# A change to a kernel

A Trainium2 kernel in Tile for eight cores. Each change is traced through the code before it is run; then its result is given, and at the end why.

## The inputs

From the reference program:

~~~python
D_MODEL = 1024
BATCH = 1
SEQ = 1024
DEPTH = 1
N_MEM = 256
EPS = 1e-6
MLSTM_HEADS = 4
MLSTM_HEAD_DIM = D_MODEL // 4
MLSTM_WIDTH = MLSTM_HEADS * MLSTM_HEAD_DIM
QKV_BLOCK = 4
CONV_WIDTH = 4
CHUNK = 64
ATTN_HEADS = 8
ATTN_HEAD_DIM = D_MODEL // 16
ATTN_WIDTH = ATTN_HEADS * ATTN_HEAD_DIM
ROPE_DIM = ATTN_HEAD_DIM // 4
ROPE_THETA = 500000.0
DILATED_PATTERNS = ((128, 1), (512, 4), (2048, 16))
BAND_BLOCK = 128
XATTN_HEADS = 4
XATTN_HEAD_DIM = D_MODEL // 8
XATTN_WIDTH = XATTN_HEADS * XATTN_HEAD_DIM
MIX_WIDTH = MLSTM_WIDTH + ATTN_WIDTH + XATTN_WIDTH
IN_SIZES = [MLSTM_WIDTH] * 3 + [ATTN_WIDTH] * 4 + [XATTN_WIDTH] * 2
IN_WIDTH = sum(IN_SIZES)
IN_OFFSETS = [int(o) for o in np.cumsum(IN_SIZES)[:-1]]
kernel_name = "hymba_mlstm_dilated_memory_block"
_first_inputs = setup_float32
_narrow_inputs = setup_float32
~~~

The reference program's inputs, by name, type and shape, before any split over the cores:

~~~text
x: bfloat16 [1, 1024, 1024]
mem: bfloat16 [1, 256, 1024]
g_norm: bfloat16 [1, 1024]
w_in: bfloat16 [1, 1024, 6144]
conv_w: bfloat16 [1, 4, 1024]
conv_b: bfloat16 [1, 1024]
w_q_blk: bfloat16 [1, 256, 4, 4]
w_k_blk: bfloat16 [1, 256, 4, 4]
w_v_blk: bfloat16 [1, 256, 4, 4]
w_gate: bfloat16 [1, 3072, 8]
b_gate: bfloat16 [1, 8]
g_head: bfloat16 [1, 1024]
skip: bfloat16 [1, 1024]
g_mem: bfloat16 [1, 1024]
w_mem_kv: bfloat16 [1, 1024, 1024]
w_out: bfloat16 [1, 2048, 1024]
g_final: bfloat16 [1024]
~~~

## The kernel

This version passes the check below. Parts that the changes do not touch are left out, as marked.

~~~python
import math
import numpy as np
import concourse.bass as bass
from concourse import mybir
from concourse.replica_groups import get_cc_xor_peer_info
F32 = mybir.dt.float32
BF16 = mybir.dt.bfloat16
ACT = mybir.ActivationFunctionType
ALU = mybir.AluOpType
AX = mybir.AxisListType
S = 1024
D = 1024
EPS = 1e-6
NEG = -30000.0
def input_shard_spec():
    head = ("core_a", "core_b")
    return {
        "conv_w": (None, None, head),
        "conv_b": (None, head),
        "w_q_blk": (None, head, None, None),
        "w_k_blk": (None, head, None, None),
        "w_v_blk": (None, head, None, None),
        "g_head": (None, head),
        "skip": (None, head),
    }
def _tables():
# ... lines 27 to 42 left out
    rope = np.stack([np.tile(cs, (2, 1)), np.tile(sn, (2, 1))], axis=1)
# ... lines 44 to 69 left out
def kernel(tc, ins, outs):
# ... lines 71 to 91 left out
    POOL = [mybir.EngineType.Pool]
    def route(arm, rank):
        p = get_cc_xor_peer_info(arm.logical, (arm.logical % 8) ^ rank)
        return dict(pid=p.peer_pid, routing_id=p.peer_routing_id, dma_engine_mask=p.peer_dma_mask)
    def arrivals(arm, rank):
        x_ = (arm.logical % 8) ^ rank
        return bin(get_cc_xor_peer_info(arm.logical ^ x_, x_).peer_dma_mask).count("1")
    from contextlib import ExitStack
    with ExitStack() as es:
        cpool = es.enter_context(tc.tile_pool(name="consts", bufs=1))
        big = es.enter_context(tc.tile_pool(name="big", bufs=1))
        wk = es.enter_context(tc.tile_pool(name="work", bufs=2))
        sm = es.enter_context(tc.tile_pool(name="small", bufs=4))
        ps = es.enter_context(tc.tile_pool(name="ps", bufs=4, space=bass.MemoryType.PSUM))
        ps2 = es.enter_context(tc.tile_pool(name="ps2", bufs=2, space=bass.MemoryType.PSUM))
        def after(dma, first):
            tc.add_manual_dep(
                dma.ins, first.ins.name,
                mybir.DependencyInfo(mybir.DependencyClass.Sync, mybir.DependencyReason.DATA),
                reason="bulk loads behind the exchange",
            )
        cb = cpool.tile([128, 292], BF16, name="cb")
        nc.sync.dma_start(out=cb[:], in_=cb_d[:, :])
        cf = cpool.tile([128, 512], F32, name="cf")
        nc.sync.dma_start(out=cf[:], in_=cf_d[:, :])
        vec = cpool.tile([32, 128], BF16, name="vec")
        nc.gpsimd.dma_start(out=vec[0:8, :], in_=ins["g_norm"][0].rearrange("(a b) -> a b", b=128))
        nc.gpsimd.dma_start(out=vec[8:16, :], in_=ins["g_mem"][0].rearrange("(a b) -> a b", b=128))
        nc.gpsimd.dma_start(out=vec[16:24, :], in_=ins["conv_w"][0].rearrange("w (t b) -> (w t) b", b=128))
        nc.gpsimd.dma_start(out=vec[24:26, :], in_=ins["conv_b"][0].rearrange("(t b) -> t b", b=128))
        nc.gpsimd.dma_start(out=vec[26:28, :], in_=ins["g_head"][0].rearrange("(t b) -> t b", b=128))
        nc.gpsimd.dma_start(out=vec[28:30, :], in_=ins["skip"][0].rearrange("(t b) -> t b", b=128))
        blkw = cpool.tile([128, 2, 3, 4], BF16, name="blkw")
        for i, nm in enumerate(("w_q_blk", "w_k_blk", "w_v_blk")):
# ... lines 126 to 128 left out
        for g in range(2):
            t = big.tile([128, 4, D], BF16, name=f"xrow{g}")
            xt += [t[:, j, :] for j in range(4)]
        def xload(lb):
            hh = h if lb < 4 else ho
            nc.sync.dma_start(out=xt[lb], in_=x[bass.ds(hh * 128 + 256 * (lb % 4), 128), :])
        for lb in range(4):
            xload(lb)
        xh = big.tile([16, D], BF16, name="xh")
# ... lines 138 to 140 left out
        def wload(name, offs, eng):
            t = big.tile([128, 8, sum(n for _, n in offs)], BF16, name=name)
            o = 0
            dmas = []
            for src, n in offs:
                dmas.append(
                    eng.dma_start(out=t[:, :, o : o + n], in_=w_in[:, bass.ds(src, n)].rearrange("(k p) c -> p k c", p=128))
                )
                o += n
            return t, dmas
        w_xm, _ = wload("w_xm", [(m * 256, 256)], nc.sync)
        hs_ = cpool.tile([128, 2], F32, name="hs_")
        nc.sync.dma_start(out=hs_[:], in_=hs_d[bass.ds(h, 1), :, :].rearrange("o p c -> p (o c)"))
        eh = cpool.tile([8, 512], F32, name="eh")
        nc.sync.dma_start(out=eh[:], in_=eh_d[bass.ds(h, 1), :, :].rearrange("o p c -> p (o c)"))
        wgt = cpool.tile([128, 3, 2, 8], BF16, name="wgt")
# ... lines 157 to 165 left out
        rope = cpool.tile([128, 2, S], BF16, name="rope")
        nc.sync.dma_start(out=rope[:], in_=rope_d[bass.ds(h, 1), :, :, :].rearrange("o p b c -> p (o b) c"))
        bgb = cpool.tile([128, 2], BF16, name="bgb")
        nc.sync.dma_start(out=bgb[:, 0:1], in_=ins["b_gate"][0][bass.ds(m, 1)].partition_broadcast(128))
        nc.sync.dma_start(out=bgb[:, 1:2], in_=ins["b_gate"][0][bass.ds(m + 4, 1)].partition_broadcast(128))
        amask = cpool.tile([128, S], F32, name="amask")
        nc.sync.dma_start(out=amask[:], in_=amask_d[:, :])
        def late_loads(first):
            dmas = []
            w_x, d = wload("w_x", [(5120 + m * 128, 128), (5632 + m * 128, 128)], nc.sync)
            dmas += d
            memt = big.tile([128, 2, D], BF16, name="memt")
            dmas.append(nc.sync.dma_start(out=memt[:], in_=mem.rearrange("(b p) d -> p b d", p=128)))
            w_kvt = big.tile([128, 8, 256], BF16, name="w_kvt")
            for i in range(2):
                dmas.append(
                    nc.sync.dma_start(
                        out=w_kvt[:, :, 128 * i : 128 * i + 128],
                        in_=w_kv[:, bass.ds(m * 128 + 512 * i, 128)].rearrange("(k p) c -> p k c", p=128),
                    )
                )
            w_o = {}
            for i in (3, 2, 0, 1):
                w_o[i] = big.tile([128, 4, D], BF16, name=f"w_o{i}", **({"tag": f"xrow{i}"} if i < 2 else {}))
# ... lines 190 to 197 left out
            xres = big.tile([128, D], BF16, name="xres")
            dmas.append(nc.sync.dma_start(out=xres[:], in_=x[bass.ds(pid * 128, 128), :]))
            gfin = cpool.tile([128, D], BF16, name="gfin")
            dmas.append(nc.sync.dma_start(out=gfin[:], in_=ins["g_final"][:].partition_broadcast(128)))
            for i, d in enumerate(dmas):
                after(d, first if i < 2 else dmas[i - 2])
            return w_x, memt, w_kvt, w_o, xres, gfin
        ident = cb[:, 0:128]
        perm = cb[:, 128:256]
# ... lines 207 to 211 left out
        mhalf = cpool.tile([128, 8], F32, name="mhalf")
        nc.vector.memset(mhalf[:], -0.5)
        onecol = cpool.tile([128, 8], F32, name="onecol")
        nc.vector.memset(onecol[:], 1.0)
        zcol = cpool.tile([8, 1], F32, name="zcol")
        nc.vector.memset(zcol[:], 0.0)
        pre = cpool.tile([128, 9], F32, name="pre")
        nc.vector.memset(pre[:, 0:1], 0.0)
        carry = cpool.tile([1, 9], F32, name="carry")
        nc.vector.memset(carry[:, 0:1], 0.0)
        def fold_g(wt, n, g, eng):
            for k in range(8):
                eng.tensor_scalar(wt[:, k, 0:n], wt[:, k, 0:n], g[:, k : k + 1], 1.0, ALU.mult, ALU.mult)
        def weave(main, fill):
            owed = 0.0
            for w in main:
                owed += w
                while owed > 0:
                    try:
                        owed -= next(fill)
                    except StopIteration:
                        break
        late = []
        def flush():
            while late:
                late.pop(0)()
        def chain(*gens):
            for g in gens:
                yield from g
        def drain(g):
            for _ in g:
                pass
        def mix(a, b, share):
            owed = 0.0
            for c in a:
                yield c
                owed += c * share + 0.05
                while owed > 0:
                    try:
                        d = next(b)
                    except StopIteration:
                        break
                    owed -= d
                    yield d
            yield from b
        ORDERED = {mybir.EngineType.PE, mybir.EngineType.Activation, mybir.EngineType.DVE}
        es.enter_context(tc.manual_schedule(engines=ORDERED))
        def small_weights():
            for t in range(2):
                pb = ps.tile([128, 3, 128], BF16, tag="mm", name="pb")
# ... lines 262 to 265 left out
            pa = ps.tile([128, 512], F32, tag="mm", name="pa")
# ... lines 267 to 272 left out
            yield 0.5
            nc.scalar.activation(AQ[:].rearrange("p t c -> p (t c)"), pa[:, 0:256], ACT.Copy, scale=0.25 / 16.0)
            for t in range(2):
                for kind in range(2):
# ... lines 277 to 280 left out
        AQ = cpool.tile([128, 2, 128], BF16, name="AQ")
        WG = cpool.tile([128, 2, 2, 16], BF16, name="WG")
        class Rows:
            def __init__(self, src, n, dst):
                self.src, self.n, self.dst = src, n, dst
            def square(self, on_act):
                n = self.n
                self.ss = sm.tile([128, 1], F32, tag="ss", name="ss", bufs=10)
                if on_act:
                    junk = wk.tile([128, D], BF16, tag="P", name="junk")
                    nc.scalar.activation(junk[0:n, :], self.src, ACT.Square, accum_out=self.ss[0:n, :])
                else:
                    junk = wk.tile([128, D], BF16, tag="hs", name="junk", bufs=1)
                    nc.vector.tensor_tensor_reduce(
                        junk[0:n, :], self.src, self.src, 1.0, 0.0, ALU.mult, ALU.add, self.ss[0:n, :]
                    )
            def mean(self):
                n = self.n
                ms = sm.tile([128, 1], F32, tag="ms", name="ms", bufs=10)
                nc.vector.tensor_scalar(ms[0:n, :], self.ss[0:n, :], 1.0 / D, EPS, ALU.mult, ALU.add)
                self.rs = sm.tile([128, 1], F32, tag="rs", name="rs", bufs=10)
                nc.gpsimd.tensor_tensor(self.rs[0:n, :], ms[0:n, :], mhalf[0:n, 0:1], ALU.pow)
            def scale(self):
                n = self.n
                self.xn = wk.tile([128, D], BF16, tag="PT", name="xn", bufs=3)
                nc.vector.tensor_scalar(self.xn[0:n, :], self.src, self.rs[0:n, :], None, ALU.mult)
            def transpose(self):
                n = self.n
                self.pt = ps.tile([128, 8, 128], BF16, tag="mm", name="pt")
                for k in range(8):
                    nc.tensor.transpose(self.pt[:, k, 0:n], self.xn[0:n, 128 * k : 128 * k + 128], ident[0:n, 0:n])
            def store(self, on_act):
                src = self.pt[:, :, 0 : self.n]
                if len(self.dst.shape) == 4:
                    src = src.rearrange("p k (j c) -> p k j c", j=4)
                if on_act:
                    nc.scalar.copy(self.dst, src)
                else:
                    nc.vector.tensor_copy(self.dst, src)
        xT = big.tile([128, 8, 4 * 132 + 512], BF16, name="xT")
# ... lines 321 to 330 left out
        own[1].mean()
        own[0].scale()
        own[0].transpose()
        own[3].square(False)
        own[1].scale()
        own[1].transpose()
        own[2].mean()
        own[3].mean()
        halo.mean()
        own[0].store(True)
        own[2].scale()
        own[2].transpose()
        own[1].store(False)
        halo.scale()
        halo.transpose()
        own[3].scale()
        pv = ps.tile([128, 32], BF16, tag="mm", name="pv")
        nc.tensor.transpose(pv[:, 0:30], vec[0:30, :], ident[0:30, 0:30])
        vv = cpool.tile([128, 32], F32, name="vv")
        nc.vector.tensor_copy(vv[:, 0:30], pv[:, 0:30])
        gn = vv[:, 0:8]
        gm = vv[:, 8:16]
        hb = cpool.tile([128, 2], F32, name="hb")
        gsk = cpool.tile([128, 4], F32, name="gsk")
        nc.vector.tensor_scalar(hb[:], vv[:, 24:26], 0.5, None, ALU.mult)
        nc.vector.tensor_scalar(gsk[:, 0:2], vv[:, 26:28], 0.5, None, ALU.mult)
        nc.vector.tensor_scalar(gsk[:, 2:4], vv[:, 28:30], 0.25, None, ALU.mult)
        fold_g(w_xm, 256, gn, nc.vector)
        halo.store(False)
        own[2].store(True)
# ... lines 361 to 366 left out
        BD = cpool.tile([128, 2, 3, 128], BF16, name="BD")
        BDT = cpool.tile([128, 2, 3, 128], BF16, name="BDT")
        for t in range(2):
            for i in range(3):
                nc.gpsimd.tensor_tensor(
                    BD[:, t, i, :].rearrange("p (n d) -> p n d", d=4),
                    blkw[:, t, i, :].unsqueeze(1).broadcast_to([128, 32, 4]),
# ... lines 374 to 376 left out
        dg = cpool.tile([128, 2, 4, 128], BF16, name="dg")
        for t in range(2):
            for w in range(4):
                nc.gpsimd.tensor_scalar(dg[:, t, w, :], ident, vv[:, 16 + 2 * w + t : 17 + 2 * w + t], 1.0, ALU.mult, ALU.mult)
        smallw = small_weights()
        xm = big.tile([128, 2, 4, 132], BF16, name="xm")
        kvo = big.tile([128, 1024 + 1028], BF16, name="kvo")
        kvr = big.tile([128, 1024 + 1028], BF16, name="kvr")
# ... lines 385 to 389 left out
        for t in range(2):
            for hf in range(2):
                p = ps.tile([128, 2, 132], F32, tag="mm", name="p")
# ... lines 393 to 403 left out
        for t in range(2):
            p = ps.tile([128, 512], F32, tag="mm", name="p")
# ... lines 406 to 410 left out
            u = wk.tile([128, 512], BF16, tag="u", name="u")
            nc.scalar.activation(u[:], p[:], ACT.Tanh, bias=hb[:, t : t + 1], scale=0.5)
            u1 = wk.tile([128, 512], BF16, tag="u1", name="u1")
            nc.vector.tensor_scalar(u1[:], u[:], 1.0, None, ALU.add)
            nc.vector.scalar_tensor_tensor(xco[:, t, :], p[:], vv[:, 24 + t : 25 + t], u1[:], ALU.add, ALU.mult)
            oth[t].scale()
        for g in range(2):
            p = ps.tile([128, 2, 256], F32, tag="mm", name="p")
            for b in range(2):
                for t in range(2):
                    nc.tensor.matmul(
                        p[:, b, 128 * t : 128 * t + 128], xm[:, t, 2 * g + b, 4:132], BD[:, t, 2, :], start=True, stop=True
                    )
            nc.scalar.activation(vmo[:, 2 * g : 2 * g + 2, 0:256], p[:], ACT.Copy, scale=0.5)
        gsend = cpool.tile([16, 512], BF16, name="gsend")
        p = ps.tile([128, 512], F32, tag="mm", name="p")
# ... lines 427 to 437 left out
        grecv = cpool.tile([16, 512], BF16, name="grecv")
# ... lines 439 to 442 left out
        with tc.collective(replica_groups=groups, shared_outs=[kvr[:]], sems=1, stream="p") as cc:
            for arm in tc.SwitchCoreId(POOL, n=128):
                mate = (arm.logical % 8) ^ 1
                cc.remote_dma(kvr[:], kvo[:], remote_sem=cc.sems[0], **route(arm, mate))
                cc.wait_inc(cc.sems[0], arrivals(arm, mate), acquire=[kvr[:]])
        w_x, memt, w_kvt, w_o, xres, gfin = late_loads(gcopy)
        fold_g(w_at, 256, gn, nc.gpsimd)
        fold_g(w_zo, 512, gn, nc.gpsimd)
        qm = big.tile([128, 2, 512], BF16, name="qm")
        def f_q():
            for t in range(2):
                p = ps.tile([128, 512], F32, tag="mm", name="p")
                nc.tensor.matmul(p[:], AQ[:, t, :], xco[:, t, :], start=True, stop=True)
                nc.scalar.copy(qm[:, t, :], p[:])
                yield 0.25
        def f_oth():
            oth[2].scale()
            for j in (1, 2, 3):
                oth[j].transpose()
                if j == 1:
                    oth[3].scale()
                yield 0.5
                oth[j].store(False)
        qk = big.tile([128, S], BF16, name="qk")
        kT = big.tile([64, S], BF16, name="kT")
        va = big.tile([128, 8, 64], BF16, name="va")
        sza = big.tile([128, 8, 64], BF16, name="sza")
        def cols(o, k):
            return xo[:, k, :, 4:132] if o == 0 else xr[:, k, :].rearrange("p (j c) -> p j c", j=4)
        def glob(ap, hh):
            if len(ap.shape) == 2:
                ap = ap.rearrange("p (j b c) -> p j b c", b=2, c=128)
            else:
                ap = ap.rearrange("p (j b) c -> p j b c", b=2)
            return ap[:, :, bass.ds(hh, 1), :].rearrange("p j b c -> p (j b) c")
        qr = [None, None]
        def f_qk(o):
            p = ps.tile([128, 4, 128], F32, tag="mm", name="p")
            for k in range(8):
                nc.tensor.matmul(p[:], w_at[:, k, 0:128], cols(o, k), start=(k == 0), stop=(k == 7))
                if k in (1, 3, 5):
                    yield 0.5
            qr[o] = wk.tile([128, 4, 128], BF16, tag="qr", name="qr")
            nc.scalar.copy(qr[o][:], p[:])
            yield 0.5
        def f_rope():
            for o in range(2):
                sl = slice(512 * o, 512 * o + 512)
                p2 = ps.tile([128, 4, 128], F32, tag="mm", name="p2")
                nc.tensor.matmul(
                    p2[:].rearrange("p j c -> p (j c)"), perm, qr[o][:].rearrange("p j c -> p (j c)"), start=True, stop=True
                )
                t2 = wk.tile([128, 4, 128], BF16, tag="t2", name="t2")
                nc.gpsimd.tensor_tensor(t2[:], qr[o][:], rope[:, 0, sl].rearrange("p (j c) -> p j c", j=4), ALU.mult)
                t1 = wk.tile([128, 4, 128], BF16, tag="t1", name="t1")
                nc.vector.tensor_tensor(t1[:], p2[:], rope[:, 1, sl].rearrange("p (j c) -> p j c", j=4), ALU.mult)
                nc.gpsimd.tensor_tensor(glob(qk[:], h if o == 0 else ho), t1[:], t2[:], ALU.add)
                yield 0.25
            nc.vector.tensor_copy(kT[:], qk[64:128, :])
        def f_v(o):
            for hh in (h if o == 0 else ho,):
                p = ps.tile([128, 4, 128], F32, tag="mm", name="p")
                for b in range(4):
                    for k in range(8):
                        nc.tensor.matmul(
                            p[:, b, :], cols(o, k)[:, b, :], w_at[:, k, 128:256], start=(k == 0), stop=(k == 7)
                        )
                    if b < 3:
                        yield 0.5
                nc.scalar.activation(glob(va[:], hh), p[:, :, 0:64], ACT.Copy, scale=0.5)
                u = wk.tile([128, 4, 64], BF16, tag="u", name="u")
                nc.scalar.activation(u[:], p[:, :, 64:128], ACT.Tanh, scale=0.5)
                flush()
                late.append(
                    lambda hh=hh, u=u, p=p: nc.vector.scalar_tensor_tensor(
                        glob(sza[:], hh), u[:], 1.0, p[:, :, 64:128], ALU.add, ALU.mult
                    )
                )
                yield 0.5
        zm = big.tile([128, 2, 512], BF16, name="zm")
        om = big.tile([128, 4, 256], BF16, name="om")
        sgz = big.tile([128, 2, 2, 512], BF16, name="sgz", tag="w_xm")
        skz = sgz[:, 0, :, :]
        gz = sgz[:, 1, :, :]
        def f_z():
            for t in range(2):
                p = ps.tile([128, 512], F32, tag="mm", name="p")
                for k in range(8):
                    nc.tensor.matmul(
                        p[:].rearrange("p (j c) -> p j c", j=4), w_zo[:, k, 128 * t : 128 * t + 128], cols(0, k),
                        start=(k == 0), stop=(k == 7),
                    )
                    if k == 3:
                        yield 1.0
                nc.gpsimd.tensor_scalar(skz[:, t, :], xco[:, t, :], gsk[:, 2 + t : 3 + t], 1.0, ALU.mult, ALU.mult)
                u = wk.tile([128, 512], BF16, tag="u", name="u")
                nc.scalar.activation(u[:], p[:], ACT.Tanh, scale=0.5)
                flush()
                def silu_z(t=t, u=u, p=p):
                    nc.vector.scalar_tensor_tensor(zm[:, t, :], u[:], 1.0, p[:], ALU.add, ALU.mult)
                    nc.gpsimd.tensor_tensor(skz[:, t, :], skz[:, t, :], zm[:, t, :], ALU.mult)
                    nc.gpsimd.tensor_scalar(gz[:, t, :], zm[:, t, :], gsk[:, t : t + 1], 1.0, ALU.mult, ALU.mult)
                late.append(silu_z)
                yield 1.0
        def f_om():
            for g in range(2):
                p = ps.tile([128, 2, 256], F32, tag="mm", name="p")
                for b in range(2):
                    j = 2 * g + b
                    for k in range(8):
                        nc.tensor.matmul(
                            p[:, b, :], xo[:, k, j, 4:132], w_zo[:, k, 256:512], start=(k == 0), stop=(k == 7)
                        )
                    if b == 0:
                        yield 1.0
                omg = om[:, 2 * g : 2 * g + 2, :]
                nc.scalar.activation(omg, p[:], ACT.Tanh, scale=0.5)
                nc.gpsimd.tensor_scalar(omg, omg, 1.0, 1.0, ALU.add, ALU.mult)
                flush()
                yield 1.0
        al = cpool.tile([128, 3, 4], F32, name="al")
        bb = big.tile([128, 512], F32, name="bb")
        bm = big.tile([128, 4, 128], F32, name="bm")
        em = cpool.tile([128, 4], F32, name="em")
        def g_chain():
            pg = ps.tile([128, 4, 2, 2], F32, tag="mm", name="pg")
# ... lines 569 to 575 left out
            bg = sm.tile([128, 2], F32, tag="bg", name="bg")
            nc.vector.tensor_copy(bg[:], bgb[:])
            fg = sm.tile([128, 8], F32, tag="fg", name="fg")
            nc.vector.tensor_scalar(fg[:], pgv[:, :, 1], bg[:, 1:2], None, ALU.add)
            af = sm.tile([128, 8], F32, tag="af", name="af")
            nc.vector.scalar_tensor_tensor(af[:], fg[:], -1.0, fg[:], ALU.mult, ALU.min)
            ef = sm.tile([128, 8], F32, tag="ef", name="ef")
            nc.scalar.activation(ef[:], af[:], ACT.Exp)
            lnf = sm.tile([128, 8], F32, tag="lnf", name="lnf")
            nc.scalar.activation(lnf[:], ef[:], ACT.Ln, bias=1.0)
            nc.scalar.preload_act_table_set("exp_and_others")
            li = sm.tile([128, 8], F32, tag="li", name="li")
            nc.vector.tensor_scalar(li[:], pgv[:, :, 0], bg[:, 0:1], None, ALU.add)
            lf = sm.tile([128, 8], F32, tag="lf", name="lf")
            nc.vector.scalar_tensor_tensor(lf[:], fg[:], 0.0, lnf[:], ALU.min, ALU.subtract)
            nc.vector.tensor_tensor_scan(pre[:, 1:9], onecol[:], lf[:], 0.0, ALU.mult, ALU.add)
            yield 1.8
            pF = ps.tile([128, 8], F32, tag="mm", name="pF")
            nc.tensor.matmul(pF[:], trif, lf[:], start=True, stop=False)
            nc.tensor.matmul(pF[:], onesf, pre[:, 0:8], start=False, stop=True)
            at = sm.tile([128, 8], F32, tag="at", name="at")
            nc.vector.tensor_tensor(at[:], li[:], pF[:], ALU.subtract)
            Ft = sm.tile([128, 8], F32, tag="Ft", name="Ft")
            nc.vector.tensor_copy(Ft[:], pF[:])
            yield 0.8
            pr = ps.tile([8, 128], F32, tag="mm", name="pr")
            nc.tensor.transpose(pr[:], at[:], identf)
            loc = sm.tile([8, 128], F32, tag="loc", name="loc", bufs=1)
            nc.vector.tensor_tensor_scan(loc[:], zcol[:].broadcast_to([8, 128]), pr[:], 0.0, ALU.max, ALU.max)
            atv = at[:].rearrange("p (j b) -> p j b", b=2)
            nc.vector.tensor_copy(al[:, 0, :], atv[:, :, bass.ds(h, 1)].rearrange("p j b -> p (j b)"))
            nc.vector.tensor_copy(al[:, 1, :], atv[:, :, bass.ds(ho, 1)].rearrange("p j b -> p (j b)"))
            yield 0.9
            pl = ps.tile([1, 8], F32, tag="mm", name="pl")
            nc.tensor.matmul(pl[:], loc[:, 127:128], identf[0:8, 0:8], start=True, stop=True)
            nc.vector.tensor_tensor_scan(carry[:, 1:9], zcol[0:1, :].broadcast_to([1, 8]), pl[:], 0.0, ALU.max, ALU.max)
            nc.vector.tensor_scalar(al[:, 2, :], al[:, 1, :], hs_[:, 1:2], None, ALU.add)
            yield 0.7
            pcol = ps.tile([8, 1], F32, tag="mm", name="pcol")
            nc.tensor.matmul(pcol[:], carry[0:1, 0:8], onesf[0:1, 0:1], start=True, stop=True)
            cmx = sm.tile([8, 128], F32, tag="cmx", name="cmx", bufs=1)
            nc.vector.tensor_tensor(cmx[:], loc[:], pcol[:].broadcast_to([8, 128]), ALU.max)
            yield 0.7
            pb_ = ps.tile([128, 512], F32, tag="mm", name="pb_")
            for j in range(4):
                cs = slice(128 * j, 128 * j + 128)
                nc.tensor.matmul(pb_[:, cs], eh[:, cs], cmx[:], start=True, stop=True)
            pm = ps.tile([128, 8], F32, tag="mm", name="pm")
            nc.tensor.transpose(pm[:], cmx[:], identf[0:8, 0:8])
            nc.scalar.copy(bb[:], pb_[:])
            nc.vector.tensor_tensor(
                bm[:], pb_[:].rearrange("p (j c) -> p j c", j=4), trim.unsqueeze(1).broadcast_to([128, 4, 128]), ALU.add
            )
            mo = sm.tile([128, 8], F32, tag="mo", name="mo")
            nc.vector.tensor_tensor(mo[:], pm[:], Ft[:], ALU.add)
            nc.scalar.activation(
                em[:], mo[:].rearrange("p (j b) -> p j b", b=2)[:, :, bass.ds(h, 1)].rearrange("p j b -> p (j b)"),
                ACT.Exp, scale=-1.0,
            )
            yield 1.2
        WT = big.tile([128, 2, 4, 512], BF16, name="WT")
        def w_chain():
            pend = None
            for o in range(2):
                xk = xco if o == 0 else xcr
                for i in range(4):
                    c0 = 128 * i
                    E_ = wk.tile([128, 512], BF16, tag="E", name="E_", bufs=3)
                    if o == 0:
                        nc.scalar.activation(E_[:, c0 : c0 + 128], bm[:, i, :], ACT.Exp, bias=al[:, 0, i : i + 1])
                    else:
                        nc.scalar.activation(E_[:, c0 : c0 + 128], bb[:, c0 : c0 + 128], ACT.Exp, bias=al[:, 2, i : i + 1])
                    if i < 3:
                        nc.scalar.activation(
                            E_[:, c0 + 128 : 512], bb[:, c0 + 128 : 512], ACT.Exp, bias=al[:, o, i : i + 1]
                        )
                    p = ps.tile([128, 512], F32, tag="mm", name="p")
                    for t in range(2):
                        nc.tensor.matmul(
                            p[:, c0:512], xk[:, t, c0 : c0 + 128], qm[:, t, c0:512], start=(t == 0), stop=(t == 1)
                        )
                    nc.vector.tensor_tensor(WT[:, o, i, c0:512], p[:, c0:512], E_[:, c0:512], ALU.mult)
                    yield 0.5
        yTj = big.tile([128, 4, 2, 128], BF16, name="yTj")
        def h_chain():
            pv4 = ps2.tile([128, 4, 256], F32, tag="big", name="pv4")
            pden = ps.tile([128, 4], F32, tag="mm", name="pden")
            for j in range(4):
                n = 0
                for o in range(2):
                    vk = vmo if o == 0 else vmr
                    for i in range(j + 1):
                        lhs = WT[:, o, i, 128 * j : 128 * j + 128]
                        nc.tensor.matmul(pv4[:, j, :], lhs, vk[:, i, 0:256], start=(n == 0), stop=(n == 2 * j + 1))
                        n += 1
            for j in range(4):
                n = 0
                for o in range(2):
                    vk = vmo if o == 0 else vmr
                    for i in range(j + 1):
                        lhs = WT[:, o, i, 128 * j : 128 * j + 128]
                        nc.tensor.matmul(pden[:, j : j + 1], lhs, vk[:, i, 256:257], start=(n == 0), stop=(n == 2 * j + 1))
                        n += 1
            h0 = wk.tile([128, 4, 256], F32, tag="hs", name="h0", bufs=1)
            hsum = sm.tile([128, 4], F32, tag="hsum", name="hsum")
            for j in range(4):
                nc.vector.tensor_tensor_reduce(
                    h0[:, j, :], pv4[:, j, :], om[:, j, :], 1.0, 0.0, ALU.mult, ALU.add, hsum[:, j : j + 1]
                )
            nm = sm.tile([128, 4], F32, tag="nm", name="nm")
            nc.vector.tensor_scalar(nm[:], hsum[:], -1.0 / 256.0, None, ALU.mult)
            dm = sm.tile([128, 4], F32, tag="dm", name="dm")
            nc.vector.scalar_tensor_tensor(dm[:], pden[:], -1.0, em[:], ALU.mult, ALU.max)
            nc.vector.tensor_tensor(dm[:], pden[:], dm[:], ALU.max)
            rd = sm.tile([128, 4], F32, tag="rd", name="rd")
            nc.vector.reciprocal(rd[:], dm[:])
            yield 0.5
            ssq = sm.tile([128, 4], F32, tag="ssq", name="ssq")
            for j in range(4):
                junk = wk.tile([128, 256], BF16, tag="o1", name="junk")
                nc.scalar.activation(junk[:], h0[:, j, :], ACT.Square, bias=nm[:, j : j + 1], accum_out=ssq[:, j : j + 1])
                yield 0.5
            ve = sm.tile([128, 4], F32, tag="ve", name="ve")
            nc.vector.scalar_tensor_tensor(ve[:], ssq[:], 1.0 / 256.0, rd[:], ALU.mult, ALU.mult)
            nc.vector.tensor_tensor(ve[:], ve[:], rd[:], ALU.mult)
            nc.vector.tensor_scalar(ve[:], ve[:], EPS, None, ALU.add)
            rv = sm.tile([128, 4], F32, tag="rv", name="rv")
            nc.gpsimd.tensor_tensor(rv[:], ve[:], mhalf[:, 0:4], ALU.pow)
            nc.gpsimd.tensor_tensor(rv[:], rv[:], rd[:], ALU.mult)
            nmr = sm.tile([128, 4], F32, tag="nmr", name="nmr")
            nc.gpsimd.tensor_tensor(nmr[:], rv[:], nm[:], ALU.mult)
            hn = wk.tile([128, 4, 256], BF16, tag="hn", name="hn", bufs=1)
            for j in range(4):
                nc.gpsimd.tensor_scalar(hn[:, j, :], h0[:, j, :], rv[:, j : j + 1], nmr[:, j : j + 1], ALU.mult, ALU.add)
            yield 3.5
            for jj in range(2):
                pt = ps.tile([128, 2, 2, 128], BF16, tag="mm", name="pt")
                for j2 in range(2):
                    for t in range(2):
                        nc.tensor.transpose(pt[:, j2, t, :], hn[:, 2 * jj + j2, 128 * t : 128 * t + 128], ident)
                cs = slice(256 * jj, 256 * jj + 256)
                yT = wk.tile([128, 2, 2, 128], BF16, tag="yT", name="yT")
                nc.vector.tensor_tensor(yT[:], pt[:], gz[:, :, cs].rearrange("p t (j c) -> p j t c", j=2), ALU.mult)
                nc.gpsimd.tensor_tensor(
                    yTj[:, 2 * jj : 2 * jj + 2, :, :], yT[:], skz[:, :, cs].rearrange("p t (j c) -> p j t c", j=2), ALU.add
                )
                yield 1.0
        ya = big.tile([128, 8, 64], BF16, name="ya")
        att = {}
        def a_scores(qb):
            L = 128 * (qb + 1)
            pS = ps2.tile([128, S], F32, tag="big", name="pS")
            for c0 in range(0, L, 512):
                n = min(512, L - c0)
                nc.tensor.matmul(
                    pS[:, c0 : c0 + n], qk[0:64, 128 * qb : 128 * qb + 128], kT[:, c0 : c0 + n], start=True, stop=True
                )
            sm_t = wk.tile([128, S], F32, tag="sm_t", name="sm_t")
            mxa = sm.tile([128, 1], F32, tag="mxa", name="mxa")
            nc.vector.tensor_tensor_reduce(
                sm_t[:, 0:L], pS[:, 0:L], amask[:, S - L : S], -0.125, 3.0e38, ALU.add, ALU.min, mxa[:]
            )
            la = sm.tile([128, 1], F32, tag="la", name="la")
            P = wk.tile([128, S], BF16, tag="P", name="P")
            nc.scalar.activation(P[:, 0:L], sm_t[:, 0:L], ACT.Exp, bias=mxa[:], scale=-1.0, accum_out=la[:])
            att[qb] = [P, la]
        def a_transpose(qb):
            P, la = att[qb]
            rla = sm.tile([128, 1], F32, tag="rla", name="rla")
            nc.vector.reciprocal(rla[:], la[:])
            pt = ps.tile([128, 8, 128], BF16, tag="mm", name="pt")
            for b in range(qb + 1):
                nc.tensor.transpose(pt[:, b, :], P[:, 128 * b : 128 * b + 128], ident)
            PT = wk.tile([128, 8, 128], BF16, tag="PT", name="PT", bufs=3)
            nc.scalar.copy(PT[:, 0 : qb + 1, :], pt[:, 0 : qb + 1, :])
            att[qb] = [PT, rla]
        def a_out(qb):
            PT, rla = att[qb]
            po = ps.tile([128, 64], F32, tag="mm", name="po")
            for b in range(qb + 1):
                nc.tensor.matmul(po[:], PT[:, b, :], va[:, b, :], start=(b == 0), stop=(b == qb))
            nc.vector.scalar_tensor_tensor(ya[:, qb, :], po[:], rla[:], sza[:, qb, :], ALU.mult, ALU.mult)
        def f_att():
            for i in range(10):
                if i < 8:
                    a_scores(i)
                    yield 0.07 * (i + 1)
                if 1 <= i < 9:
                    a_transpose(i - 1)
                    yield 0.07 * i
                if i >= 2:
                    a_out(i - 2)
                    yield 0.04 * (i - 1)
        mT = big.tile([128, 8, 256], BF16, name="mT")
        kx = big.tile([128, 256], BF16, name="kx")
        vx = big.tile([128, 2, 128], BF16, name="vx")
        qx = big.tile([128, 512], BF16, name="qx")
        szx = big.tile([128, 512], BF16, name="szx")
        yx = big.tile([128, 512], BF16, name="yx")
        px = big.tile([128, 4, 256], BF16, name="px")
        pxT = big.tile([128, 2, 512], BF16, name="pxT")
        memrows = [Rows(memt[:, b, :], 128, mT[:, :, 128 * b : 128 * b + 128]) for b in range(2)]
        def mem_norm():
            for r in memrows:
                r.square(True)
            for r in memrows:
                r.mean()
        def f_x1():
            mem_norm()
            fold_g(w_kvt, 256, gm, nc.vector)
            yield 0.0
            for r in memrows:
                r.scale()
            for r in memrows:
                r.transpose()
                r.store(False)
                yield 0.5
            p = ps.tile([128, 512], F32, tag="mm", name="p")
            for k in range(8):
                nc.tensor.matmul(p[:, 0:256], w_kvt[:, k, 0:128], mT[:, k, :], start=(k == 0), stop=(k == 7))
                if k == 3:
                    yield 0.5
            nc.scalar.copy(kx[:], p[:, 0:256])
            yield 0.5
            p = ps.tile([128, 2, 128], F32, tag="mm", name="p")
            for b in range(2):
                for k in range(8):
                    nc.tensor.matmul(
                        p[:, b, :], mT[:, k, 128 * b : 128 * b + 128], w_kvt[:, k, 128:256], start=(k == 0), stop=(k == 7)
                    )
                if b == 0:
                    yield 0.5
            nc.scalar.activation(vx[:], p[:], ACT.Copy, scale=0.5)
            yield 0.5
        def f_x2():
            fold_g(w_x, 256, gn, nc.vector)
            p = ps.tile([128, 4, 128], F32, tag="mm", name="p")
            for k in range(8):
                nc.tensor.matmul(p[:], w_x[:, k, 0:128], cols(0, k), start=(k == 0), stop=(k == 7))
                if k == 3:
                    yield 1.0
            nc.scalar.copy(qx[:], p[:].rearrange("p j c -> p (j c)"))
            yield 1.0
            p = ps.tile([128, 4, 128], F32, tag="mm", name="p")
            for k in range(8):
                nc.tensor.matmul(p[:], w_x[:, k, 128:256], cols(0, k), start=(k == 0), stop=(k == 7))
                if k == 3:
                    yield 1.0
            pf = p[:].rearrange("p j c -> p (j c)")
            u = wk.tile([128, 512], BF16, tag="u", name="u")
            nc.scalar.activation(u[:], pf, ACT.Tanh, scale=0.5)
            yield 1.0
            nc.vector.scalar_tensor_tensor(szx[:], u[:], 1.0, pf, ALU.add, ALU.mult)
        def f_x3():
            psx = ps2.tile([128, 4, 256], F32, tag="big", name="psx")
            for j in range(4):
                nc.tensor.matmul(psx[:, j, :], qx[:, 128 * j : 128 * j + 128], kx[:], start=True, stop=True)
            xs = 128.0 ** -0.5
            mx = sm.tile([128, 4], F32, tag="mx", name="mx")
            nc.vector.tensor_reduce(mx[:], psx[:], AX.X, ALU.max)
            nmx = sm.tile([128, 4], F32, tag="nmx", name="nmx")
            nc.vector.tensor_scalar(nmx[:], mx[:], -xs, None, ALU.mult)
            lx = sm.tile([128, 4], F32, tag="lx", name="lx")
            for j in range(4):
                nc.scalar.activation(
                    px[:, j, :], psx[:, j, :], ACT.Exp, bias=nmx[:, j : j + 1], scale=xs, accum_out=lx[:, j : j + 1]
                )
            yield 0.5
            rlx = sm.tile([128, 4], F32, tag="rlx", name="rlx")
            nc.vector.reciprocal(rlx[:], lx[:])
            for j in range(4):
                nc.vector.tensor_scalar(px[:, j, :], px[:, j, :], rlx[:, j : j + 1], None, ALU.mult)
            yield 0.0
            pt = ps.tile([128, 2, 512], BF16, tag="mm", name="pt")
            for j in range(4):
                for b in range(2):
                    nc.tensor.transpose(pt[:, b, 128 * j : 128 * j + 128], px[:, j, 128 * b : 128 * b + 128], ident)
            nc.vector.tensor_copy(pxT[:], pt[:])
            yield 0.5
            p = ps.tile([128, 512], F32, tag="mm", name="p")
            for b in range(2):
                nc.tensor.matmul(p[:], vx[:, b, :], pxT[:, b, :], start=(b == 0), stop=(b == 1))
            nc.vector.tensor_tensor(yx[:], p[:], szx[:], ALU.mult)
            yield 0.5
        rym = big.tile([128, 4, 256], BF16, name="rym")
        ryx = big.tile([128, 4, 128], BF16, name="ryx")
        rya = big.tile([128, 8, 64], BF16, name="rya")
        done = set()
        def mark(name, gen):
            yield from gen
            done.add(name)
        def until(name, fill):
            while name not in done:
                next(fill, None)
        fill = chain(
            f_q(), mix(chain(f_qk(0), f_v(0)), f_oth(), 0.6), f_qk(1), f_rope(), mix(f_v(1), f_x1(), 1.0),
        )
        spent = 0.0
        while spent < 3.0:
            spent += next(fill)
        weave(g_chain(), fill)
        flush()
        fa = mark("att", f_att())
        fill = chain(
            fill, mix(chain(mark("om", f_om()), f_x2(), mark("z", f_z()), mark("x", f_x3())), fa, 0.45)
        )
        weave(w_chain(), fill)
        until("om", fill)
        flush()
        with tc.collective(replica_groups=groups, shared_outs=[rym[:], rya[:], ryx[:]], sems=3, stream="y") as cc:
            sm_, sa_, sx_ = cc.sems
            hc = h_chain()
            owed = next(hc)
            until("z", fill)
            flush()
            weave(hc, fill)
            for arm in tc.SwitchCoreId(POOL, n=128):
                r = arm.logical % 8
                for j in range(4):
                    cc.remote_dma(
                        rym[:, r // 2, :], yTj[:, j, :, :].rearrange("p t c -> p (t c)"), remote_sem=sm_,
                        **route(arm, 2 * j + r % 2),
                    )
            until("att", fill)
            inc_a = cc.remote_dma_broadcast_einops(rya[:], ya[:], remote_sem=sa_, rearrange="R p S c -> S p R c")
            until("x", fill)
            for arm in tc.SwitchCoreId(POOL, n=128):
                r = arm.logical % 8
                for j in range(4):
                    cc.remote_dma(
                        ryx[:, r // 2, :], yx[:, 128 * j : 128 * j + 128], remote_sem=sx_,
                        **route(arm, 2 * j + r % 2),
                    )
                inc = sum(arrivals(arm, 2 * q + r % 2) for q in range(4))
                cc.wait_inc(sm_, inc, acquire=[rym[:]])
                cc.wait_inc(sa_, inc_a, acquire=[rya[:]])
                cc.wait_inc(sx_, inc, acquire=[ryx[:]])
        def ytile(kt):
            if kt >= 12:
                return ryx[:, kt - 12, :]
            if kt >= 8:
                return yTa[:, kt - 8, :]
            return rym[:, kt // 2, 128 * (kt % 2) : 128 * (kt % 2) + 128]
        pO = ps2.tile([128, D], F32, tag="big", name="pO")
        order = list(range(0, 8)) + list(range(12, 16))
        for i, kt in enumerate(order):
            for c in range(2):
                nc.tensor.matmul(
                    pO[:, 512 * c : 512 * c + 512], ytile(kt), w_o[kt // 4][:, kt % 4, 512 * c : 512 * c + 512],
                    start=(i == 0), stop=False,
                )
        yTa = big.tile([128, 4, 128], BF16, name="yTa")
        pt = ps.tile([128, 4, 128], BF16, tag="mm", name="pt")
        for kt in range(4):
            nc.tensor.transpose(pt[:, kt, :], rya[:, 2 * kt : 2 * kt + 2, :].rearrange("p r c -> p (r c)"), ident)
        nc.vector.tensor_copy(yTa[:], pt[:])
        xgs = big.tile([128, 2, D], F32, name="xgs", tag="w_zo")
        xg = xgs[:, 0, :]
        xsum = xgs[:, 1, :]
        sf = sm.tile([128, 2], F32, tag="sf", name="sf")
        for c in range(2):
            cs = slice(512 * c, 512 * c + 512)
            for kt in range(8, 12):
                nc.tensor.matmul(pO[:, cs], ytile(kt), w_o[kt // 4][:, kt % 4, cs], start=False, stop=(kt == 11))
            nc.vector.tensor_tensor(xsum[:, cs], pO[:, cs], xres[:, cs], ALU.add)
            junk = wk.tile([128, 512], BF16, tag="P", name="junk")
            nc.scalar.activation(junk[:], xsum[:, cs], ACT.Square, accum_out=sf[:, c : c + 1])
            nc.vector.tensor_tensor(xg[:, cs], xsum[:, cs], gfin[:, cs], ALU.mult)
        msf = sm.tile([128, 1], F32, tag="msf", name="msf")
        nc.vector.tensor_tensor(msf[:], sf[:, 0:1], sf[:, 1:2], ALU.add)
        nc.vector.tensor_scalar(msf[:], msf[:], 1.0 / D, EPS, ALU.mult, ALU.add)
        rf = sm.tile([128, 1], F32, tag="rf", name="rf")
        nc.gpsimd.tensor_tensor(rf[:], msf[:], mhalf[:, 0:1], ALU.pow)
        fin = big.tile([128, D], BF16, name="fin")
        nc.vector.tensor_scalar(fin[:, 0:640], xg[:, 0:640], rf[:], None, ALU.mult)
        nc.scalar.activation(fin[:, 640:D], xg[:, 640:D], ACT.Copy, scale=rf[:])
        allr = big.tile([128, 8, D], BF16, name="allr", tag="xT")
        with tc.collective(replica_groups=groups, shared_outs=[allr[:]], sems=4, stream="f") as cc:
            for arm in tc.SwitchCoreId(POOL, n=128):
                r = arm.logical % 8
                if r:
                    cc.remote_dma(allr[:, r, :], fin[:], remote_sem=cc.sems[r // 2], **route(arm, 0))
                else:
                    cc.wait_entry_barrier(synchronizes=[allr[:]])
                    for g in range(4):
                        lo = 1 if g == 0 else 2 * g
                        inc = sum(arrivals(arm, q) for q in range(lo, 2 * g + 2))
                        cc.wait_inc(cc.sems[g], inc, acquire=[allr[:, lo : 2 * g + 2, :]])
        with tc.If(pid == 0):
            nc.sync.dma_start(out=out[0:128, :], in_=fin[:])
            nc.sync.dma_start(out=out[128:256, :], in_=allr[:, 1, :])
            for g in range(1, 4):
                nc.sync.dma_start(
                    out=out[256 * g : 256 * g + 256, :].rearrange("(r p) c -> p r c", p=128),
                    in_=allr[:, 2 * g : 2 * g + 2, :],
                )
~~~

## The check

Each version is built for the chip and then run in the instruction-level simulator with its race detector on. The run must end, and the outputs must be finite and agree with the reference within bounds. A version can fail by a data race, a semaphore race, a deadlock, NaN or inf, wrong values, a read of memory that it has not written, or a refusal by the build. The simulator fills memory that was never written with NaN and refuses most reads of bytes that still belong to an earlier tile. Tile gives a tile its slot at its first write; tiles of one tag take their slots in the order in which the code first writes them, while other ready work may be reordered; a deadlock over slots is found when the kernel is built.

## Change 1, to the kernel above

~~~diff
--- before.py
+++ after.py
@@ -775,15 +775,17 @@
         px = big.tile([128, 4, 256], BF16, name="px")
         pxT = big.tile([128, 2, 512], BF16, name="pxT")
         memrows = [Rows(memt[:, b, :], 128, mT[:, :, 128 * b : 128 * b + 128]) for b in range(2)]
+        def mem_scale():
+            fold_g(w_kvt, 256, gm, nc.gpsimd)
+            fold_g(w_x, 256, gn, nc.gpsimd)
+            yield 0.0
         def mem_norm():
             for r in memrows:
                 r.square(True)
             for r in memrows:
                 r.mean()
+            yield 0.0
         def f_x1():
-            mem_norm()
-            fold_g(w_kvt, 256, gm, nc.vector)
-            yield 0.0
             for r in memrows:
                 r.scale()
             for r in memrows:
@@ -808,7 +810,6 @@
             nc.scalar.activation(vx[:], p[:], ACT.Copy, scale=0.5)
             yield 0.5
         def f_x2():
-            fold_g(w_x, 256, gn, nc.vector)
             p = ps.tile([128, 4, 128], F32, tag="mm", name="p")
             for k in range(8):
                 nc.tensor.matmul(p[:], w_x[:, k, 0:128], cols(0, k), start=(k == 0), stop=(k == 7))
@@ -868,7 +869,7 @@
             while name not in done:
                 next(fill, None)
         fill = chain(
-            f_q(), mix(chain(f_qk(0), f_v(0)), f_oth(), 0.6), f_qk(1), f_rope(), mix(f_v(1), f_x1(), 1.0),
+            f_q(), mix(chain(f_qk(0), f_v(0)), f_oth(), 0.6), f_qk(1), mem_norm(), f_rope(), f_v(1), mem_scale(),
         )
         spent = 0.0
         while spent < 3.0:
@@ -877,7 +878,7 @@
         flush()
         fa = mark("att", f_att())
         fill = chain(
-            fill, mix(chain(mark("om", f_om()), f_x2(), mark("z", f_z()), mark("x", f_x3())), fa, 0.45)
+            fill, mix(chain(mark("om", f_om()), f_x1(), mark("z", f_z()), f_x2(), mark("x", f_x3())), fa, 0.45)
         )
         weave(w_chain(), fill)
         until("om", fill)
~~~

### Trace

1. Hunks in order.
   - Hunk 1 adds the generator `mem_scale` (folds `w_kvt[128,8,256]` and `w_x` on gpsimd). It makes `mem_norm` a generator (tags P, ss, ms, rs) and strips both from `f_x1`.
   - Hunk 2 drops the vector fold of `w_x` from `f_x2`.
   - Hunk 3 puts `mem_norm()` before `f_rope()` and `mem_scale()` after `f_v(1)`, and takes `f_x1` out.
   - Hunk 4 makes the order om, x1, z, x2, x3 inside the mix with `fa`. This affects tags PT (3 slots), u (2), mm (4 PSUM slots) and big.

2. Folding. `w_kvt` and `w_x` are each scaled once, since both old lines are gone. `chain(fill, mix(...))` exhausts `mem_scale` before `f_om` starts, so both writes are traced before the matmuls of `f_x1` and `f_x2`, and Tile orders the reads after them. All operands are SBUF, and `gm` and `gn` are slices of `vv`, so the Trainium skill's PSUM page, which bars GpSimd from PSUM, is respected. `fold_g(w_at, 256, gn, nc.gpsimd)` has the same form.

3. Does the earlier `mem_norm` block ACT for ever? `r.square(True)` waits for the `memt` DMA, which `after` chains to the first `w_x` load and through it to `gcopy`. Those are traced earlier and need nothing from `f_rope`. Part of `late_loads` is not printed; the printed loads of `w_x`, `memt` and `w_kvt` come before the `w_o` tiles that reuse xrow slots. The pool folds wait on the same loads, so no cycle closes.

4. Statistics slots. ss, ms and rs have 10 slots: own 4, halo 1, oth 4, mem 2 make 11, in the old order. The two mem `rs` tiles now live until `f_x1`, but nothing later takes that tag. Junk in P precedes every `a_scores` P, as in the old order.

5. PT: can `f_x1` starve? Both `scale()` calls come before the transposes, now amid attention, where two PT tiles can be live. With both live, xn1 would wait for a slot to be released, by an `a_out` or by `r0.transpose`. So run `mix` with share 0.45; each om yield of 1.0 adds 0.5.
   - om1: 0.50; S0 .43, S1 .29, T0 .22, S2 .01, T1 -.13.
   - om2: .37; O0 .33, S3 .05, T2 -.16.
   - om3: .34; O1 .26, S4 -.09.
   - om4: .41; T3 .13, O2 .01, S5 -.41.

   O2 is issued on PE before `f_x1`, so only PT3 is live. PT3, xn0 and xn1 make exactly three.

6. The next trips: r0 yields 0.5, owed -.41 + .275 = -.135, so no attention step runs. Then `r1.transpose` is issued, owed .14, and T4 runs (-.21). By then both xn tiles have their last PE reader queued ahead, so T4 finds a slot. The nearest positive margin is .01, far above float error. The interleaving with `w_chain` or `h_chain` does not alter this inner order.

7. Does attention read `sza` too early? The `late` write of `f_v(1)` is emitted by `flush()` before om2's yield at the latest. O0 comes after om2, so it follows that write.

8. Tag u and `late`. f_z takes u0 and u1; silu 0 is flushed after the second tanh and silu 1 stays in `late`. `until("z")` returns when `f_z` is resumed to its end, and the same `next` runs `f_x2` to its first yield at k==3, before any u. `flush()` follows at once, so `f_x2` takes its u with a free slot. Could z end earlier? Fill before the mix costs about 10.5, while 3.0 + 6.1 + 4.0 is spent by the end of `w_chain`, which falls inside om.

9. mm with 4 slots. Around the end of z, the live ones are silu 1's `p` and the new `f_x2` `p`; attention's `pt` and `po` have readers queued in their own step. During `weave(hc, fill)` one `f_x2` `p` is live beside transients. `f_x1` carries one accumulating `p`. The count before any allocation stays under four. big: `pv4`, `pS` and `psx` are each read within their step.

10. mT, kx and vx are written in x1, qx and szx in x2 (szx on resumption, before x3 starts), and x3 reads kx, vx, qx and szx last. `gz` and `skz` are flushed before `weave(hc)`, which reads them. `until("x")` precedes the send of `yx`. No semaphore count changes.

11. Weighing: the riskiest access is xn1 taking the third PT slot. It is closed by O2 being emitted before `f_x1`. No fault was found on the printed lines, so a pass is forecast.

Verdict before the run: it passes the check (chance of passing: 86 in 100).

### Result

The version passed the check.

## Why change 1 passed

A near version deadlocked:

~~~text
concourse.bass_interp.DeadlockException: Deadlock detected!
Tile allr_3038 (needed by I-3040, InstRemoteDMABroadcastHostgenTriggerAnt from kernel.py::954) is waiting for a slot of tag 'xT' of pool 'big' (bufs=1); all of that tag's slots are held by xT_189.
Tile PT_1127 (needed by I-1128, InstTensorCopy from kernel.py::750) is waiting for a slot of tag 'PT' (without tag= or offset=, a tile's tag is its name) of pool 'work' (bufs=3); all of that tag's slots are held by PT_1112, xn_1050, xn_1052.
Tile p_1150 (needed by I-1151, InstMatmult from kernel.py::654) is waiting for a slot of tag 'mm' of pool 'ps' (bufs=4); all of that tag's slots are held by p_1070, p_1132, p_992, pt_1124.
[cut]
~~~

From that version to this one:

~~~diff
--- before.py
+++ after.py
@@ -777,6 +777,4 @@
         memrows = [Rows(memt[:, b, :], 128, mT[:, :, 128 * b : 128 * b + 128]) for b in range(2)]
         def mem_scale():
-            for r in memrows:
-                r.scale()
             fold_g(w_kvt, 256, gm, nc.gpsimd)
             fold_g(w_x, 256, gn, nc.gpsimd)
@@ -789,4 +787,6 @@
             yield 0.0
         def f_x1():
+            for r in memrows:
+                r.scale()
             for r in memrows:
                 r.transpose()
~~~

The likeliest break is tag PT, which has three slots shared by attention's `PT` and the memory rows' `xn`. `f_x1` now sits behind `f_om` in the stream mixed with attention. Its two `r.scale()` writes come at its start, after `a_out(2)` has been emitted: by the mix arithmetic, four om yields end with T3, O2 and S5. Only the tile of T3 is then live, so it and the two `xn` tiles make exactly three. The transposes that release the `xn` tiles follow before T4 asks for a slot.

The near version ran `r.scale()` in `mem_scale`, before attention began. Its message says PT_1127 waits while the slots are held by PT_1112, xn_1050 and xn_1052. Those `xn` tiles wait for transposes placed after `f_om`.

PT_1112 likely belongs to the first `a_transpose`, and its reader `a_out(0)` stands later on PE. PE is stopped before it, at p_1150, which by its line, 654, is the `w_chain` matmul. That matmul needs an `mm` slot, and pt_1124 holds one until the ACT copy into PT_1127. The other three, likely the `p` tiles of `f_v(1)`, `f_om` and the `w_chain` step before, are read by ACT behind that copy, or by DVE work that waits for such ACT work. The cycle closes there. The `allr` wait on xT_189 is likely a consequence.

The deciding rule comes from the code and the message: engines in `ORDERED` keep the written order, so a claim deadlocks if every release that could serve it stands behind it on those engines or waits for work that does.

On a chip. No chip run of this version is shown, and a pass in the simulator leaves that open.

The trace in hindsight. The forecast was right. Steps 5 and 6 decided it: the recount gives .01 left after O2, -.41 after S5, -.135 at the first memory row and -.21 after T4, so three `PT` tiles at most are live. The fill before the mix recounts to 10.5 and the spending to 13.1. Step 9 asserted its bound on the `mm` slots without listing every trip; the pass settles that doubt for the build. Steps 3 and 4 lean partly on left-out lines, the rest of `late_loads` and the first uses of `Rows`.

To carry over. When work is moved in a stream interleaved with another that shares a slot tag, count the live tiles of that tag at each claim, and where they fill its slots, check that the release of at least one of them does not wait behind the claim on the ordered engines.
